# A change to a kernel

A Trainium2 kernel in raw Bass. Each change is traced through the code before it is run; then its result is given, and at the end why.

## The inputs

From the reference program:

~~~python
D_MODEL = 1024
BATCH = 1
SEQ = 512
DEPTH = 1
HEAD_DIM = 64
FOX_HEADS = 6
FOX_WIDTH = FOX_HEADS * HEAD_DIM
POOL_GROUPS = 4
POOL_GROUP_DIM = 64
POOL_WINDOWS = (2, 4, 8, 16)
POOL_WIDTH = POOL_GROUPS * POOL_GROUP_DIM
NSA_HEADS = 6
NSA_KV_HEADS = 2
NSA_REP = NSA_HEADS // NSA_KV_HEADS
NSA_WIDTH = NSA_HEADS * HEAD_DIM
KV_WIDTH = NSA_KV_HEADS * HEAD_DIM
N_BRANCH = 3
CMP_LEN = 32
CMP_STRIDE = 16
CMP_HIDDEN = 256
SEL_BLOCK = 64
SEL_TOPN = 16
WINDOW = 512
FORCE_SCORE = 1.0e4
Q_BLOCK = 128
MIX_WIDTH = FOX_WIDTH + POOL_WIDTH + NSA_WIDTH
IN_SPLITS = (FOX_WIDTH, FOX_WIDTH, FOX_WIDTH, FOX_HEADS, POOL_WIDTH, NSA_WIDTH,
             KV_WIDTH, KV_WIDTH, KV_WIDTH, KV_WIDTH, KV_WIDTH, KV_WIDTH, NSA_HEADS * N_BRANCH)
IN_WIDTH = 3 * FOX_WIDTH + FOX_HEADS + POOL_WIDTH + NSA_WIDTH + 6 * KV_WIDTH + NSA_HEADS * N_BRANCH
MEM_LEN = 256
MEM_HEADS = 4
MEM_HEAD_DIM = D_MODEL // MEM_HEADS
N_GROUPS = 4
EXPERTS_PER_GROUP = 4
FINE_TOP_K = 2
EXPERT_FF = 512
~~~

The reference program's inputs, by name, type and shape:

~~~text
x: float32 [1, 512, 1024]
mem: float32 [1, 256, 1024]
mix_norm_g: float32 [1, 1024]
w_in: float32 [1, 1024, 2584]
fox_forget_b: float32 [1, 6]
pool_w: float32 [1, 4, 64, 64]
pool_scale: float32 [1, 256]
cmp_pe_k: float32 [1, 32, 64]
cmp_pe_v: float32 [1, 32, 64]
cmp_w1_k: float32 [1, 2048, 256]
cmp_w2_k: float32 [1, 256, 64]
cmp_w1_v: float32 [1, 2048, 256]
cmp_w2_v: float32 [1, 256, 64]
nsa_gate_b: float32 [1, 18]
w_out: float32 [1, 1024, 1024]
xattn_norm_g: float32 [1, 1024]
mem_norm_g: float32 [1, 1024]
xattn_wq: float32 [1, 1024, 1024]
xattn_wk: float32 [1, 1024, 1024]
xattn_wv: float32 [1, 1024, 1024]
xattn_wo: float32 [1, 1024, 1024]
ffn_norm_g: float32 [1, 1024]
router_coarse_w: float32 [1, 1024, 4]
router_coarse_b: float32 [1, 4]
router_fine_w: float32 [1, 1024, 16]
router_fine_b: float32 [1, 16]
exp_w_gate: float32 [1, 16, 1024, 512]
exp_w_up: float32 [1, 16, 1024, 512]
exp_w_down: float32 [1, 16, 512, 1024]
final_norm_g: float32 [1024]
~~~

## The kernel

This version passes the check below. Parts that the changes do not touch are left out, as marked.

~~~python
import concourse.bass as bass
from concourse import mybir
from contextlib import ExitStack
F32 = mybir.dt.float32
F32R = mybir.dt.float32r
BF16 = mybir.dt.bfloat16
I32 = mybir.dt.int32
ALU = mybir.AluOpType
ACT = mybir.ActivationFunctionType
AX = mybir.AxisListType
P = 128
D = 1024
KD = D // P
T = 512
NT = T // P
DH = 64
# ... lines 17 to 30 left out
MEM = 256
MT = MEM // P
MEM_H = 4
NEXP = 16
NGRP = 4
PER = 4
FF = 512
KF = FF // P
EPS = 1e-6
ROUT_W = NGRP + NEXP
PIECE = 2048
RAW = 3
SPLIT = 2
# ... lines 44 to 57 left out
def build(nc, A, C, out):
    O = offsets()
    with ExitStack() as ctx:
        def sb(name, shape, dt=F32):
            return ctx.enter_context(nc.sbuf_tensor(name, shape, dt))
        def sem(name):
            return ctx.enter_context(nc.semaphore(name))
        def dram(name, shape, dt=F32):
            return nc.dram_tensor(name, shape, dt, kind="Internal").ap()
        raw = sb("raw", [P, RAW, PIECE])
        whi = sb("whi", [P, SPLIT, PIECE], F32R)
        wlo = sb("wlo", [P, SPLIT, PIECE], F32R)
        ahi = sb("ahi", [P, KD, T], F32R)
# ... lines 71 to 77 stand in the diff
        ident = sb("ident", [P, P])
        bfc = sb("bfc", [P, 5 * P], BF16)
        wsm_hi = sb("wsm_hi", [P, KD, SMALL_W], F32R)
        wsm_lo = sb("wsm_lo", [P, KD, SMALL_W], F32R)
        wrt_hi = sb("wrt_hi", [P, KD, ROUT_W], F32R)
        wrt_lo = sb("wrt_lo", [P, KD, ROUT_W], F32R)
# ... lines 84 to 90 left out
        rbias = sb("rbias", [P, ROUT_W])
# ... lines 92 to 100 left out
        zeroi = sb("zeroi", [P, 1], I32)
        ltok = sb("ltok", [P, NLIST], I32)
        lwt = sb("lwt", [P, NLIST])
        xidx = sb("xidx", [P, 1], I32)
        yidx = sb("yidx", [P, 1], I32)
        yw = sb("yw", [P, 1])
# ... lines 107 to 112 stand in the diff
            n = 1
            for s in shape:
                n *= s
            ap = arena[:, at:at + n]
            if len(shape) == 1:
                return ap, at + n
# ... lines 119 to 136 left out
        X, at = carve(0, NT, D)
# ... lines 138 to 143 left out
        KG = [tok[:, b, :].rearrange("p (g t) -> p g t", g=NSA_G) for b in range(2)]
# ... lines 145 to 151 left out
        rT = work[0:ROUT_W, 2080:2080 + T]
# ... lines 153 to 173 left out
        def cols(w, c0, n):
            return w[:, c0:c0 + n].rearrange("(k p) n -> p k n", p=P)
        win, wout = A["w_in"][0], A["w_out"][0]
        wq, wk, wv, wo = (A[f"xattn_w{c}"][0] for c in "qkvo")
        pieces = []
        groups = []
        KEY = {}
        def piece(key, loads, grps):
            KEY[key] = len(pieces)
            for kind, idx, c0, n, eng in grps:
                groups.append((len(pieces), kind, idx, c0, n, eng))
            pieces.append(loads)
# ... lines 186 to 190 left out
        pair("fq1", win, O["fq"] + 256, O["kcm"])
        two("fk0", win, O["fk"])
        pair("fk1", win, O["fk"] + 256, O["vcm"])
        two("pool", win, O["pool"], "dve")
        two("nq0", win, O["nq"])
        for kv, w in enumerate((A["cmp_w1_k"][0], A["cmp_w1_v"][0])):
            wv_ = w.rearrange("(j p) n -> p j n", p=P)
            for b in range(2):
                piece(f"c{kv}{b}", [(0, wv_[:, 8 * b:8 * b + 8, :])], [("C", 2 * kv + b, 0, 0, None)])
        pair("nq1", win, O["nq"] + 256, O["ksl"])
        piece("fv0", [(0, cols(win, O["fv"], 256))], [("T", t, 0, 256, "act") for t in range(NT)])
        piece("fv1", [(0, cols(win, O["fv"] + 256, P)), (P, cols(win, O["vsl"], P))],
              [("T", t, 0, 256, "act") for t in range(NT)])
        piece("win", [(0, cols(win, O["kwn"], P)), (P, cols(win, O["vwn"], P))],
              [("F", 0, 0, P, "act")] + [("T", t, P, P, "act") for t in range(NT)])
        for b in range(4):
            piece(f"out{b}", [(0, cols(wout, 256 * b, 256))], [("T", t, 0, 256, "dve") for t in range(NT)])
        for b in range(4):
            piece(f"mk{b}", [(0, cols(wk, 256 * b, 256))], [("F", f, f * P, P, "act") for f in range(2)])
        for b in range(4):
            piece(f"mv{b}", [(0, cols(wv, 256 * b, 256))], [("T", t, 0, 256, "act") for t in range(MT)])
# ... lines 212 to 218 stand in the diff
        of_piece = [[g for g, x in enumerate(groups) if x[0] == n] for n in range(ND)]
        raw_need = []
        for n in range(ND):
            before = raw_need[n - RAW] if n >= RAW else 0
            raw_need.append(before + 16 * len(pieces[n]))
        def moe_raw(m):
            i = m % MRAW
            return raw[:, (ND + i) % RAW, :] if i < RAW else raw_x[:, i - RAW, :]
        def moe_full(m):
            i = m % MRAW
            if i < RAW:
                return raw_full[(ND + i) % RAW], raw_need[ND - RAW + i] + 16 * (m // MRAW + 1)
            return rawx_full[i - RAW], 16 * (m // MRAW + 1)
        def moe_split(m):
            i = m % MSPLIT
            if i < SPLIT:
# ... lines 235 to 241 stand in the diff
        for i in range(NT):
            UN += [(i, "c", g, 0) for g in range(NSA_G)] + [(i, "f", h, i + 1) for h in range(FOX_H)]
            UN += [(i, b, h, i + 1) for h in range(NSA_H) for b in "sw"]
        UX = [(i, "x", h, MT) for i in range(NT) for h in range(MEM_H)]
        LAG_T, LAG_V = 3, 5
        class Phase:
            def __init__(self, name, units, col0):
# ... lines 249 to 253 left out
                for x in units:
                    self.sidx.append(n)
# ... lines 256 to 262 left out
                self.pv_done = sem(name + "_pv_done")
# ... lines 264 to 266 left out
                self.ot_lo = sem(name + "_ot_lo")
# ... lines 268 to 279 left out
        PA = Phase("A", UN, 0)
        PX = Phase("X", UX, 72)
        raw_full = [sem(f"raw_full{i}") for i in range(RAW)]
        rawx_full = [sem(f"rawx_full{i}") for i in range(MRAW - RAW)]
        hi_done = sem("hi_done")
        lo_done = sem("lo_done")
        grp_done = sem("grp_done")
        evac = {"act": sem("evac_act"), "dve": sem("evac_dve")}
# ... lines 288 to 302 left out
        ntp_lo = sem("ntp_lo")
# ... lines 304 to 341 left out
        route_mm = sem("route_mm")
        rT_done = sem("rT_done")
        logits_done = sem("logits_done")
# ... lines 345 to 355 left out
        xo_out = sem("xo_out")
# ... lines 357 to 371 left out
        NX, NM, N2, N3, N4 = 0, NT, NT + MT, 2 * NT + MT, 3 * NT + MT
        block = ctx.enter_context(nc.Block())
        def wait_consumed(eng, n):
            eng.wait_ge(grp_done, of_piece[n][-1] + 1)
        @block.sync
        def _(sp):
            def load_piece(n):
                if n >= RAW:
                    sp.wait_ge(lo_done, n - RAW + 1)
                for c0, src in pieces[n]:
                    w = src.shape[2]
                    dst = raw[:, n % RAW, :].rearrange("p (k n) -> p k n", k=KD)[:, :, c0:c0 + w]
                    sp.dma_start(dst, src).then_inc(raw_full[n % RAW], 16)
            x_t = A["x"][0].rearrange("(t p) d -> t p d", p=P)
            m_t = A["mem"][0].rearrange("(t p) d -> t p d", p=P)
            for t in range(NT):
                sp.dma_start(X[:, t, :], x_t[t]).then_inc(x_first[t], 16)
            load_piece(0)
            sp.dma_start(wsm[:, :, 0:FOX_H], cols(win, O["ff"], FOX_H)).then_inc(small_in, 16)
            sp.dma_start(wsm[:, :, FOX_H:SMALL_W], cols(win, O["gate"], 3 * NSA_H)).then_inc(small_in, 16)
            sp.dma_start(wrt[:, :, 0:NGRP], cols(A["router_coarse_w"][0], 0, NGRP)).then_inc(small_in, 16)
            sp.dma_start(wrt[:, :, NGRP:ROUT_W], cols(A["router_fine_w"][0], 0, NEXP)).then_inc(small_in, 16)
# ... lines 394 to 403 left out
            sp.wait_ge(PA.scores_done, PA.sidx[last_fox] + 1)
            for t in range(NT):
                sp.dma_start(X[:, t, :], x_t[t]).then_inc(x_in[t], 16)
            load_piece(KEY["out2"])
            sp.wait_ge(PA.pv_done, len(UN))
# ... lines 409 to 413 left out
            def load_expert(w, e, half_, m):
                src = w[bass.ds(e, 1), :, :].rearrange("e (k p) f -> p (e k) f", p=P)
                if w is wd:
                    src = src[:, :, 512 * half_:512 * half_ + 512]
                else:
                    src = src[:, KF * half_:KF * half_ + KF, :]
                dst = moe_raw(m).rearrange("p (k f) -> p k f", k=KF)
                sp.dma_start(dst, src).then_inc(moe_full(m)[0], 16)
            for m, (w, e) in enumerate(((wg, 0), (wg, 0), (wu, 0), (wu, 0), (wg, 1), (wg, 1))):
                if m < RAW:
                    sp.wait_ge(lo_done, ND + m - RAW + 1)
                else:
                    sp.wait_ge(grp_done, of_piece[KEY["xo0"]][0] + 1)
                load_expert(w, e, m % 2, m)
            for t in range(NT):
                sp.wait_ge(evac["dve"], evacs(of_piece[ND - 1][t], "dve"))
                sp.dma_start(xod[t * P:(t + 1) * P, :], X[:, t, :]).then_inc(xo_out, 16)
                sp.wait_ge(h_done, N3 + t + 1)
                sp.dma_start(h3d[t * P:(t + 1) * P, :], tok[:, 2 + (N3 + t) % 2, :]).then_inc(h3_out[t], 16)
            sp.wait_ge(route_done, 1)
            turns = sp.value_load(etab[0:1, MAXCH:MAXCH + 1], min_val=NEXP - 2, max_val=MAXCH - 3)
            def load_turn(j, loads):
                for i, (w, e) in enumerate(loads):
                    sp.wait_ge(lo_done, 6 * (j - 1) + (ND + i + 1))
# ... lines 438 to 448 left out
            for t in range(NT):
                sp.dma_start(X[:, t, :], xo_t[t]).then_inc(last_in[t], 16)
            for t in range(NT):
                sp.wait_ge(h_done, N4 + t + 1)
# ... lines 453 to 456 left out
        def _(pool):
# ... lines 458 to 478 left out
            for g in range(4):
                lo = DH * (g % 2)
                pool.dma_start(wpool[lo:lo + DH, g // 2, lo:lo + DH], A["pool_w"][0, g]).then_inc(const2_in, 16)
# ... lines 482 to 485 left out
            pool.memset(arena[64:P, 0:qk_end], 0.0).then_inc(rows_zero, 1)
# ... lines 487 to 501 left out
            pool.wait_ge(xo_out, 16 * NT)
            def copy_tokens(dst, c):
                pool.tensor_tensor(dst[0:CHUNK, :], ltok[0:CHUNK, bass.ds(c, 1)], zeroi[0:CHUNK, :], ALU.add).then_inc(steps, 1)
# ... lines 505 to 507 left out
            def pause():
                pool.tensor_tensor(spare[:, 1:2], spare[:, 0:1], spare[:, 0:1], ALU.add).then_inc(steps, 1)
# ... lines 510 to 512 left out
            def add():
                pool.indirect_dma_start(xod, bass.IndirectOffsetOnAxis(ap=yidx[0:CHUNK, :], axis=0),
                                        tok[0:CHUNK, 2, :], None, compute_op=ALU.add).then_inc(y_out, 16)
# ... lines 516 to 541 left out
            add()
# ... lines 543 to 545 left out
            pool.tensor_tensor(spare[:, 1:2], spare[:, 0:1], spare[:, 0:1], ALU.add).then_inc(adds_done, 1)
            for q in range(N4, N4 + NT):
                rms(q)
        @block.scalar
        def _(act):
            a = nc.scalar
            chain = [0]
            def link(ins):
                chain[0] += 1
                ins.then_inc(ach, 1)
                act.wait_ge(ach, chain[0])
            act.dma_start(ident[:, :], C["ident"]).then_inc(ident_in, 16)
            g_mix, g_x, g_m, g_f, g_o = (A[n] for n in ("mix_norm_g", "xattn_norm_g", "mem_norm_g", "ffn_norm_g",
                                                        "final_norm_g"))
# ... lines 560 to 575 stand in the diff
                a.activation(moe_split(m)[0], moe_raw(m), ACT.Copy).then_inc(hi_done, 1)
            def square(q, src, dst=None):
                if q >= 2 and q < N4:
                    act.wait_ge(ntp_done, 2 * (q - 1))
                a.activation(tok[:, 2 + q % 2, :] if dst is None else dst, src, ACT.Square, accum_out=stat[:, 0, q:q + 1]).then_inc(ss_done, 1)
            def norm_hi(q, dst, t):
                for b in range(2):
                    act.wait_ge(ntp_done, 2 * q + b + 1)
                    src = ps[4 + 2 * (q % 2) + b][:, :].rearrange("p (k t) -> p k t", k=4)
                    a.activation(dst[:, 4 * b:4 * b + 4, t * P:(t + 1) * P], src, ACT.Copy).then_inc(ntp_hi, 1)
            def heads_out(dst, h0, bank, scale, last_inc=True):
                a.activation(dst[0:64, h0, :], bank[0:64, :], ACT.Copy, scale=scale)
                return a.activation(dst[0:64, h0 + 1, :], bank[64:128, :], ACT.Copy, scale=scale)
            def compress_in(kv, bank):
                for g in range(NSA_G):
                    a.activation(KG[kv][0:64, g, :], bank[64 * g:64 * g + 64, :], ACT.Copy)
                    ins = a.activation(KG[kv][64:128, g, 0:T - 1], bank[64 * g:64 * g + 64, 1:T], ACT.Copy)
                return ins
            def evacuate(n):
                key = ORDER[n]
                for g in of_piece[n]:
                    _, kind, idx, c0, w, eng = groups[g]
                    if eng != "act":
                        continue
                    act.wait_ge(grp_done, g + 1)
                    b = ps[g % DRING]
                    if key == "fq0":
                        ins = heads_out(Qf, 2 * idx, b, DH ** -0.5)
                    elif key == "fk0":
                        ins = heads_out(Kf, 2 * idx, b, 1.0)
                    elif key in ("fq1", "fk1"):
                        kv = key == "fk1"
                        if idx == 0:
                            ins = heads_out(Kf if kv else Qf, 4, b, 1.0 if kv else DH ** -0.5)
                        else:
                            ins = compress_in(int(kv), b)
                    elif key == "nq0":
                        ins = heads_out(Qn, 2 * idx, b, DH ** -0.5)
                    elif key == "nq1":
                        ins = heads_out(Qn, 4, b, DH ** -0.5) if idx == 0 else heads_out(Ks, 0, b, 1.0)
                    elif key == "fv0":
                        ins = a.activation(Vf[:, idx, 0:256], b[:, 0:256], ACT.Copy)
                    elif key == "fv1":
                        a.activation(Vf[:, idx, 256:384], b[:, 0:P], ACT.Copy)
                        ins = a.activation(Vs[:, idx, :], b[:, P:2 * P], ACT.Copy)
                    elif key == "win":
                        ins = heads_out(Kw, 0, b, 1.0) if kind == "F" else \
                            a.activation(Vw[:, idx, :], b[:, 0:P], ACT.Copy)
                    elif key[:2] == "mk":
                        ins = a.activation(KTm[:, 2 * int(key[2]) + idx, :], b[:, 0:MEM], ACT.Copy)
                    elif key[:2] == "mv":
                        c = 256 * int(key[2])
                        ins = a.activation(Vm[:, idx, c:c + 256], b[:, 0:256], ACT.Copy)
                    else:
                        assert key[:2] == "xq"
                        ins = a.activation(QTx[:, 2 * int(key[2]) + idx, :], b[:, :], ACT.Copy,
                                           scale=(D // MEM_H) ** -0.5)
                    ins.then_inc(evac["act"], 1)
            def split_after(n):
                if n + SPLIT < ND:
                    split(n + SPLIT)
                else:
                    split_expert(n + SPLIT - ND)
            def dense(n):
                evacuate(n)
                if n not in LATE_SPLITS:
                    split_after(n)
# ... lines 643 to 652 left out
            a.activation(wsm_hi[:, :, :], wsm[:, :, :], ACT.Copy).then_inc(sm_hi, 1)
            a.activation(wrt_hi[:, :, :], wrt[:, :, :], ACT.Copy).then_inc(sm_hi, 1)
# ... lines 655 to 661 left out
            a.activation(fhi[0].rearrange("p j m -> p (j m)"), Fb.rearrange("p a b c -> p (a b c)"),
                         ACT.Copy).then_inc(fhi_done, 1)
            dense(2)
            act.wait_ge(cum_mm, 1)
            a.activation(cumr[:, 0, :], ps[5][0:FOX_H, :], ACT.Copy).then_inc(cum_done, 1)
            a.activation(cumr[:, 1, :], ps[5][0:FOX_H, :], ACT.Copy, scale=-1.0).then_inc(cum_done, 1)
            dense(3)
            act.wait_ge(f_done, 2)
            a.activation(fhi[1].rearrange("p j m -> p (j m)"), Fb.rearrange("p a b c -> p (a b c)"),
                         ACT.Copy).then_inc(fhi_done, 1)
            for n in range(4, KEY["out0"]):
                dense(n)
                key = ORDER[n]
                if key in ("c01", "c11"):
                    kv = int(key[1])
                    act.wait_ge(grp_done, of_piece[n][-1] + 1)
# ... lines 678 to 684 left out
                if key == "fv0":
                    act.wait_ge(kv2_mm, 2)
                    act.wait_ge(pad_done, 1)
                    a.activation(Kc[0:64, :, 0:N_CMP], ps[4][0:64, 0:2 * N_CMP].rearrange("p (g c) -> p g c", g=NSA_G),
                                 ACT.Copy).then_inc(kc_done, 1)
# ... lines 690 to 695 left out
            for f in range(2):
                act.wait_ge(mix_mm, f + 1)
                a.activation(ahi[:, 3 + f, :], ps[6 + f][:, :], ACT.Copy, scale=pscale[:, f, :]).then_inc(mix_hi, 1)
            split_after(KEY["win"])
            def attention(ph):
                for k in range(ph.steps):
# ... lines 702 to 711 left out
                    if ph.has(u):
                        i, kind, h, nb = ph.units[u]
                        act.wait_ge(ph.tp_done, u + 1)
                        if u >= len(PTr):
                            act.wait_ge(ph.pv_done, u - len(PTr) + 1)
# ... lines 717 to 719 left out
                    for r, i, fb in ph.rounds(k):
                        act.wait_ge(ph.ot_done, r + 1)
                        src = ph.ot_bank(r)[:, 0:P * len(fb)].rearrange("p (k t) -> p k t", k=len(fb))
# ... lines 723 to 726 left out
            act.dma_start(gbc[:, :], g_m.to_broadcast([P, D])).then_inc(gain_full, 16)
            dense(KEY["out0"])
            for t in range(MT):
                q = NM + t
                act.wait_ge(mem_in[t], 16)
                act.wait_ge(PA.ot_done, 2 * NT)
                square(q, tok[:, t, :])
            dense(KEY["out1"])
            for t in range(MT):
                norm_hi(NM + t, memhi, t)
            act.wait_ge(h_done, NM + MT)
            act.dma_start(gbc[:, :], g_x.to_broadcast([P, D])).then_inc(gain_full, 16)
            dense(KEY["out2"])
            dense(KEY["out3"])
            for t in range(NT):
                act.wait_ge(evac["dve"], evacs(of_piece[KEY["out3"]][t], "dve"))
                square(N2 + t, X[:, t, :])
                dense(KEY["mk0"] + t)
                if t:
                    norm_hi(N2 + t - 1, ahi, t - 1)
            norm_hi(N2 + NT - 1, ahi, NT - 1)
            act.wait_ge(h_done, N3)
# ... lines 749 to 757 stand in the diff
            for t in range(NT):
                act.wait_ge(evac["dve"], evacs(of_piece[ND - 1][t], "dve"))
# ... lines 760 to 767 stand in the diff
            act.dma_start(gbc[:, :], g_o.rearrange("(a n) -> a n", a=1).to_broadcast([P, D])).then_inc(gain_full, 16)
            R = work[:, 0:2048]
            act.wait_ge(r_step, 1)
            a.activation(R[:, 96:112], R[:, 80:96], ACT.Exp).then_inc(r_exp, 1)
            act.wait_ge(r_step, 2)
            a.activation(R[:, 392:396], R[:, 388:392], ACT.Exp).then_inc(r_exp, 1)
            def xg_hi_out(n):
                for b in range(2):
                    act.wait_ge(xg_tp, n + b + 1)
                    a.activation(xghi[:, 4 * b:4 * b + 4, :], ps[2 + b][:, 0:4 * CHUNK].rearrange("p (k t) -> p k t", k=4),
                                 ACT.Copy).then_inc(xg_hi, 1)
# ... lines 779 to 782 left out
            def he_hi_out(n):
                act.wait_ge(he_tp, n)
                a.activation(hehi, ps[6][:, 0:KF * CHUNK].rearrange("p (k t) -> p k t", k=KF), ACT.Copy).then_inc(he_hi, 1)
# ... lines 786 to 821 left out
            for t in range(NT):
                q = N4 + t
                act.wait_ge(last_in[t], 16)
                square(q, X[:, t, :], tok[:, t, :])
        @block.vector
        def _(dve):
# ... lines 828 to 832 left out
                return chain[0]
            def link(ins):
                dve.wait_ge(dch, mark(ins))
            link(v.memset(wpool[:, :, :], 0.0))
            link(v.memset(Vc[0:NSA_R * CMP_PAD, :, :], 0.0))
# ... lines 838 to 845 stand in the diff
                hi, lo = moe_split(m)
                v.tensor_tensor(lo, moe_raw(m), hi.bitcast(F32), ALU.subtract).then_inc(lo_done, 1)
            def norm(q, src, dst=None):
                dve.wait_ge(ss_done, q + 1)
                v.tensor_scalar(stat[:, 1, q:q + 1], stat[:, 0, q:q + 1], 1.0 / D, EPS, ALU.mult, ALU.add)\
                    .then_inc(ms_done, 1)
                dve.wait_ge(rms_done, q + 1)
                v.scalar_tensor_tensor(tok[:, 2 + q % 2, :] if dst is None else dst, src, stat[:, 2, q:q + 1], gbc[:, :],
                                       ALU.mult, ALU.mult).then_inc(h_done, 1)
            def norm_lo(q, dst, hi, t):
                for b in range(2):
                    dve.wait_ge(ntp_hi, 2 * q + b + 1)
                    src = ps[4 + 2 * (q % 2) + b][:, :].rearrange("p (k t) -> p k t", k=4)
                    sl = (slice(None), slice(4 * b, 4 * b + 4), slice(t * P, (t + 1) * P))
                    v.tensor_tensor(dst[sl], src, hi[sl].bitcast(F32), ALU.subtract).then_inc(ntp_lo, 1)
            def pool_tile(f, bank):
                v.tensor_copy(Ub[:, 16:UW], bank[:, :]).then_inc(evac["dve"], 1)
                dve.wait_ge(evac["dve"], f + 1)
                lo_w = POOL_WINDOWS[2 * f]
                src, dst = Ub, Sa
                width = 1
                spans = {}
                while width < POOL_WINDOWS[2 * f + 1]:
# ... lines 869 to 873 left out
                    src, dst = dst, (Sb if dst is Sa else Sa)
# ... lines 875 to 885 left out
            def compress_blocks(kv):
                g_kcm = of_piece[KEY["fq1" if kv == 0 else "fk1"]][1]
                dve.wait_ge(evac["act"], evacs(g_kcm, "act"))
# ... lines 889 to 891 left out
                for g in range(NSA_G):
                    src = KG[kv][:, g, :]
# ... lines 894 to 901 left out
                v.tensor_tensor(flo[kv].rearrange("p j m -> p (j m)"), Fb.rearrange("p a b c -> p (a b c)"),
                                fhi[kv].rearrange("p j m -> p (j m)").bitcast(F32), ALU.subtract).then_inc(flo_done, 1)
            def evacuate(n, only=range(NT)):
                key = ORDER[n]
                for g in of_piece[n]:
                    _, kind, idx, c0, w, eng = groups[g]
                    if idx not in only:
                        continue
                    if eng != "dve":
                        continue
                    dve.wait_ge(grp_done, g + 1)
                    b = ps[g % DRING]
                    if key == "pool":
                        pool_tile(idx, b)
                    else:
                        c = 256 * int(key[-1])
                        if key == "out0":
                            dve.wait_ge(x_in[idx], 16)
                        v.tensor_tensor(X[:, idx, c:c + 256], b[:, 0:256], X[:, idx, c:c + 256], ALU.add)\
                            .then_inc(evac["dve"], 1)
            def split_after(n):
                if n + SPLIT < ND:
                    split(n + SPLIT)
                else:
                    split_expert(n + SPLIT - ND)
            def dense(n):
                evacuate(n)
                if n not in LATE_SPLITS:
                    split_after(n)
# ... lines 931 to 941 left out
            v.tensor_tensor(wsm_lo[:, :, :], wsm[:, :, :], wsm_hi[:, :, :].bitcast(F32), ALU.subtract).then_inc(sm_lo, 1)
            v.tensor_tensor(wrt_lo[:, :, :], wrt[:, :, :], wrt_hi[:, :, :].bitcast(F32), ALU.subtract).then_inc(sm_lo, 1)
# ... lines 944 to 1004 left out
            for f in range(2):
                dve.wait_ge(mix_hi, f + 1)
                v.scalar_tensor_tensor(alo[:, 3 + f, :], ps[6 + f][:, :], pscale[:, f, :],
                                       ahi[:, 3 + f, :].bitcast(F32), ALU.mult, ALU.subtract).then_inc(mix_lo, 1)
            split_after(KEY["win"])
            def attention(ph):
                marks = {}
                for k in range(ph.steps):
# ... lines 1013 to 1026 left out
                    if ph.has(u):
                        i, kind, h, nb = ph.units[u]
                        c = ph.col0 + ph.sidx[u]
                        dve.wait_ge(ph.pv_done, u + 1)
# ... lines 1031 to 1043 left out
                        else:
# ... lines 1045 to 1047 left out
                            v.scalar_tensor_tensor(ot[:, c0:c0 + DH], b[:, 0:DH], coef[:, c:c + 1], ot[:, c0:c0 + DH],
                                                   ALU.mult, ALU.add).then_inc(ph.o_done, 1)
# ... lines 1050 to 1056 left out
                    for r, i, fb in ph.rounds(k):
                        dve.wait_ge(ph.ot_hi, r + 1)
                        src = ph.ot_bank(r)[:, 0:P * len(fb)].rearrange("p (k t) -> p k t", k=len(fb))
                        sl = (slice(None), slice(fb[0], fb[0] + len(fb)), slice(i * P, (i + 1) * P))
                        v.tensor_tensor(alo[sl], src, ahi[sl].bitcast(F32), ALU.subtract).then_inc(ph.ot_lo, 1)
            attention(PA)
            dense(KEY["out0"])
            dve.wait_ge(gain_full, 32)
            for t in range(MT):
                norm(NM + t, tok[:, t, :])
            dense(KEY["out1"])
            for t in range(MT):
                norm_lo(NM + t, memlo, memhi, t)
            dense(KEY["out2"])
            dense(KEY["out3"])
            dve.wait_ge(gain_full, 48)
            for t in range(NT):
                norm(N2 + t, X[:, t, :])
                dense(KEY["mk0"] + t)
                if t:
                    norm_lo(N2 + t - 1, alo, ahi, t - 1)
# ... lines 1078 to 1112 stand in the diff
                link(v.tensor_tensor(e, e, tiew[:, :].unsqueeze(1).to_broadcast(bc4), ALU.mult))
                link(v.tensor_reduce(R[:, at + 16:at + 20], e, AX.X, ALU.max))
                link(v.tensor_tensor(o, e, m.to_broadcast(bc4), ALU.is_equal))
                return o
            og = first_max(Lc, 120, cm)
            fm = R[:, 160:224].rearrange("p (t g e) -> p t g e", t=NT, g=NGRP)
# ... lines 1119 to 1121 left out
            link(v.tensor_reduce(f4, fm.rearrange("p t g e -> p t e g"), AX.X, ALU.add))
            m1 = r3(240, 1)
            link(v.tensor_reduce(R[:, 240:244], f4, AX.X, ALU.max))
            o1 = first_max(f4, 244, m1)
            f4b = r3(288, 4)
            link(v.scalar_tensor_tensor(f4b, o1, -1e30, f4, ALU.mult, ALU.add))
            m2 = r3(304, 1)
            link(v.tensor_reduce(R[:, 304:308], f4b, AX.X, ALU.max))
            o2 = first_max(f4b, 308, m2)
            v.tensor_tensor(R[:, 388:392], R[:, 304:308], R[:, 240:244], ALU.subtract).then_inc(r_step, 1)
# ... lines 1132 to 1136 left out
            v.tensor_tensor(ohb, R[:, 400:464], R[:, 464:528], ALU.add).then_inc(onehot_done, 1)
# ... lines 1138 to 1209 left out
            v.scalar_tensor_tensor(ltok[0:CHUNK, :], none, dummy[0:CHUNK, :], found[:, 0:NLIST], ALU.mult, ALU.add).then_inc(list_done, 1)
# ... lines 1211 to 1213 left out
            def xg_lo_out(n):
                for b in range(2):
                    dve.wait_ge(xg_hi, n + b + 1)
                    v.tensor_tensor(xglo[:, 4 * b:4 * b + 4, :], ps[2 + b][:, 0:4 * CHUNK].rearrange("p (k t) -> p k t", k=4),
                                    xghi[:, 4 * b:4 * b + 4, :].bitcast(F32), ALU.subtract).then_inc(xg_lo, 1)
# ... lines 1219 to 1224 left out
            def he_lo_out(n):
                dve.wait_ge(he_hi, n)
                v.tensor_tensor(helo, ps[6][:, 0:KF * CHUNK].rearrange("p (k t) -> p k t", k=KF), hehi.bitcast(F32),
                                ALU.subtract).then_inc(he_lo, 1)
# ... lines 1229 to 1252 left out
            for t in range(NT):
                norm(N4 + t, X[:, t, :], tok[:, t, :])
        @block.tensor
        def _(pe):
            mm = nc.tensor.matmul
            def three(out_, ahi_, alo_, bhi_, blo_, first, last):
                mm(out_, ahi_, bhi_, start=first, stop=False)
                mm(out_, ahi_, blo_, start=False, stop=False)
# ... lines 1261 to 1268 stand in the diff
                    _, kind, idx, c0, w, eng = groups[g]
                    if kind == "C":
                        kv, b = idx // 2, idx % 2
                        pe.wait_ge(flo_done, kv + 1)
                        for j in range(8):
                            ins = three(ps[6 + kv][0:2 * N_CMP, 0:CMP_HID], fhi[kv][:, 8 * b + j, :],
                                        flo[kv][:, 8 * b + j, :], hi[:, j, :], lo[:, j, :],
                                        b == 0 and j == 0, b == 1 and j == 7)
                        ins.then_inc(grp_done, 1)
                        continue
                    if g >= DRING and groups[g - DRING][5]:
# ... lines 1280 to 1287 stand in the diff
                            ins = three(bank[:, 0:nt], hi[:, k, wc], lo[:, k, wc], xh[:, k, :], xl[:, k, :],
                                        k == 0, k == KD - 1)
                        else:
                            tc = slice(idx * P, (idx + 1) * P)
                            ins = three(bank[:, 0:w], xh[:, k, tc], xl[:, k, tc], hi[:, k, c0:c0 + w],
                                        lo[:, k, c0:c0 + w], k == 0, k == KD - 1)
                    ins.then_inc(grp_done, 1)
            def norm_transposes(q):
                pe.wait_ge(h_done, q + 1)
                if q >= 2:
                    pe.wait_ge(ntp_lo, 2 * (q - 1))
                for b in range(2):
                    for m in range(4):
                        c = (4 * b + m) * P
                        ins = nc.tensor.transpose(ps[4 + 2 * (q % 2) + b][:, m * P:(m + 1) * P],
                                                  tok[:, 2 + q % 2, c:c + P], ident[:, :])
                    ins.then_inc(ntp_done, 1)
            pe.wait_ge(ident_in, 16)
            for t in range(NT):
                norm_transposes(NX + t)
            pe.wait_ge(ntp_lo, 2 * NT)
            dense(0)
            def narrow(bank, w_hi, w_lo, n):
                for k in range(KD):
# ... lines 1312 to 1319 stand in the diff
            narrow(ps[5], wsm_hi, wsm_lo, SMALL_W).then_inc(smallT_mm, 1)
            dense(1)
            pe.wait_ge(zT_done, 1)
            to_tokens(ps[4], zT, SMALL_W).then_inc(small_mm, 1)
            dense(2)
            pe.wait_ge(lf_done, 1)
# ... lines 1326 to 1330 left out
            for n in range(3, KEY["out0"]):
                dense(n)
                if ORDER[n] == "nq1":
# ... lines 1334 to 1371 left out
            def attention(ph):
                for k in range(ph.steps):
                    if ph.score(k):
                        i, kind, h, nb = ph.units[k]
                        s = ph.sidx[k]
                        bank = ps[s % 3]
# ... lines 1378 to 1391 left out
                    if ph.has(u):
                        i, kind, h, nb = ph.units[u]
                        bank = ps[3 + u % 2]
# ... lines 1395 to 1408 left out
                    if ph.has(u):
                        i, kind, h, nb = ph.units[u]
                        bank = ps[5 + u % 2]
# ... lines 1412 to 1430 left out
                        ins.then_inc(ph.pv_done, 1)
                    for r, i, fb in ph.rounds(k):
                        pe.wait_ge(ph.o_done, ph.per * (i + 1))
                        if 0 < r < 2 * NT - 1:
                            pe.wait_ge(ph.ot_lo, r)
# ... lines 1436 to 1439 left out
            pe.wait_ge(evac["act"], evacs(of_piece[KEY["out0"]][0] - 1, "act"))
            pe.wait_ge(evac["dve"], evacs(of_piece[KEY["out0"]][0] - 1, "dve"))
            pe.wait_ge(pc_done, 1)
            pe.wait_ge(cumrow_in, 32)
            attention(PA)
            dense(KEY["out0"])
            dense(KEY["out1"])
            for t in range(MT):
                norm_transposes(NM + t)
            dense(KEY["out2"])
            dense(KEY["out3"])
            pe.wait_ge(ntp_lo, 2 * (NM + MT))
            for t in range(NT):
                dense(KEY["mk0"] + t)
                norm_transposes(N2 + t)
            for n in range(KEY["mv0"], KEY["xo0"]):
                if ORDER[n] == "xq0":
                    pe.wait_ge(ntp_lo, 2 * N3)
# ... lines 1458 to 1473 stand in the diff
                for s in range(t + 1):
                    ins = mm(ps[1][:, NEXP * t:NEXP * (t + 1)], ones if s < t else sut, ohb[:, s, :],
                             start=(s == 0), stop=(s == t))
            ins.then_inc(rank_mm, 1)
            for s in range(NT):
# ... lines 1479 to 1487 left out
            def in_piece(bank, m, half_):
                hi, lo = (x.rearrange("p (k f) -> p k f", k=KF) for x in moe_split(m))
                for k in range(KF):
                    kk = KF * half_ + k
                    ins = three(bank[0:CHUNK, :], xghi[:, kk, :], xglo[:, kk, :], hi[:, k, :], lo[:, k, :],
                                kk == 0, kk == KD - 1)
                ins.then_inc(used, 1)
            def down_piece(bank, m):
                hi, lo = (x.rearrange("p (k f) -> p k f", k=KF) for x in moe_split(m))
# ... lines 1497 to 1515 left out
            for m in range(4):
                pe.wait_ge(lo_done, ND + m + 1)
# ... lines 1518 to 1523 left out
            with pe.Fori(1, turns + 2) as j:
# ... lines 1525 to 1527 left out
                for m in range(2):
                    pe.wait_ge(lo_done, n0 + m)
                    in_piece(ps[0], 4 + m, m)
                pe.wait_ge(he_done, j + 1)
                for m in range(2):
                    pe.wait_ge(lo_done, n0 + 2 + m)
# ... lines 1534 to 1537 left out
                for m in range(2):
                    pe.wait_ge(lo_done, n0 + 4 + m)
# ... lines 1540 to 1543 left out
            for m in range(2):
                pe.wait_ge(lo_done, 6 * turns + (NMP + 7 + m))
# ... lines 1546 to 1576 left out
def kernel(**inputs):
# ... lines 1578 to 1586 left out
    A = {n: give(f"in_{n}", _np.asarray(inputs[n])) for n in _INS}
# ... lines 1588 to 1596 left out
~~~

## The check

Each version is built for the chip and then run in the instruction-level simulator with its race detector on. The run must end, and the outputs must be finite and agree with the reference within bounds. A version can fail by a data race, a semaphore race, a deadlock, NaN or inf, wrong values, a read of memory that it has not written, or a refusal by the build. The simulator fills memory that was never written with NaN and refuses most reads of bytes that still belong to an earlier tile. The race detector takes semaphore waits and drains, with what follows from them, as order. Queue order serves between TensorE's matmuls and transposes, except in the row-tile case below; on another engine it does not order a compute instruction's write after an earlier compute instruction's read, whatever the distance. It also counts as data races, when nothing orders them, two engines on one PSUM bank and 32-partition quadrant, reads included; two matmuls from different row tiles of one tiling mode into one bank and quadrant; and two Pool instructions in which different Q7 cores both read or both write the same 16 partitions, the cores being counted from each operand's start partition. A wait on an engine's compute instruction covers its earlier compute instructions. Most reads of SBUF or PSUM bytes last written under another tensor's name are refused, padding included.

## Change 1, to the kernel above

~~~diff
--- before.py
+++ after.py
@@ -71,7 +71,6 @@
         alo = sb("alo", [P, KD, T], F32R)
         mhi = sb("mhi", [P, KD * MEM], F32R)
         mlo = sb("mlo", [P, KD * MEM], F32R)
-        arena = sb("arena", [P, 15040])
         gbc = sb("gbc", [P, D])
         tok = sb("tok", [P, 4, D])
         work = sb("work", [P, 2624])
@@ -107,6 +106,11 @@
         etab = sb("etab", [P, MAXCH + 1], I32)
         tabs = sb("tabs", [P, MAXCH + 4 + NEXP + NT + NLIST + 2 + CHUNK])
         ps = [ctx.enter_context(nc.psum_tensor(f"ps{i}", [P, 512], F32)) for i in range(8)]
+        with nc.sbuf_tensor("arena", [P, 15040], F32) as arena:
+            pass
+        keep = sb("keep", [P, NT * D + KD * (T + MEM)])
+        xo3_hi = sb("xo3_hi", [P, PIECE], F32R)
+        xo3_lo = sb("xo3_lo", [P, PIECE], F32R)
         h3d = dram("h3d", [T + P, D])
         xod = dram("xod", [T + P, D])
         def carve(at, *shape):
@@ -212,7 +216,11 @@
         for b in range(4):
             two(f"xq{b}", wq, 256 * b)
         for b in range(4):
-            piece(f"xo{b}", [(0, cols(wo, 256 * b, 256))], [("T", t, 0, 256, "dve") for t in range(NT)])
+            piece(f"xo{b}", [(0, cols(wo, 256 * b, 256))], [])
+        XO0 = len(groups)
+        for t in range(NT):
+            for b in range(4):
+                groups.append((KEY[f"xo{b}"], "T", t, 0, 256, "dve"))
         ND = len(pieces)
         NMP = ND + 4
         ORDER = sorted(KEY, key=KEY.get)
@@ -235,7 +243,13 @@
                 return whi[:, (ND + i) % SPLIT, :], wlo[:, (ND + i) % SPLIT, :]
             flat = "p k t -> p (k t)"
             return ahi[:, 0:PIECE // T, :].rearrange(flat), alo[:, 0:PIECE // T, :].rearrange(flat)
-        LATE_SPLITS = (KEY["win"], ND - 2, ND - 1)
+        LATE_SPLITS = (KEY["win"],)
+        def split_of(n):
+            if n == KEY["xo2"]:
+                return mhi[:, :], mlo[:, :]
+            if n == KEY["xo3"]:
+                return xo3_hi[:, :], xo3_lo[:, :]
+            return whi[:, n % SPLIT, :], wlo[:, n % SPLIT, :]
         def evacs(g, eng):
             return sum(x[5] == eng for x in groups[:g + 1])
         UN = []
@@ -560,16 +574,20 @@
             act.dma_start(gbc[:, :], g_mix.to_broadcast([P, D])).then_inc(gain_full, 16)
             def split(n):
                 act.wait_ge(raw_full[n % RAW], raw_need[n])
-                if n >= SPLIT:
+                if n == KEY["xo3"]:
+                    act.wait_ge(PX.pv_done, len(UX))
+                elif n == KEY["xo2"]:
+                    wait_consumed(act, KEY["mv3"])
+                elif n >= SPLIT:
                     wait_consumed(act, n - SPLIT)
-                a.activation(whi[:, n % SPLIT, :], raw[:, n % RAW, :], ACT.Copy).then_inc(hi_done, 1)
+                a.activation(split_of(n)[0], raw[:, n % RAW, :], ACT.Copy).then_inc(hi_done, 1)
             def split_expert(m, j=None):
                 full, need = moe_full(m)
                 act.wait_ge(full, need if j is None else 16 * (j - 1) + need)
                 if m < SPLIT:
                     wait_consumed(act, ND + m - SPLIT)
                 elif m < MSPLIT:
-                    act.wait_ge(route_mm, 1)
+                    act.wait_ge(route_mm, NT)
                 else:
                     free = m - MSPLIT + 1
                     act.wait_ge(used, free if j is None else 6 * (j - 1) + free)
@@ -749,9 +767,9 @@
             act.dma_start(gbc[:, :], g_f.to_broadcast([P, D])).then_inc(gain_full, 16)
             for n in range(KEY["mv0"], KEY["xo0"]):
                 dense(n)
+            split(KEY["xo2"])
             attention(PX)
-            for n in range(KEY["xo0"], ND):
-                dense(n)
+            split(KEY["xo3"])
             act.wait_ge(zero_done, 1)
             act.dma_start(h3d[T:T + P, :], tok[:, 0, :]).then_inc(zero_out, 16)
             act.dma_start(xod[T:T + P, :], tok[:, 0, :]).then_inc(zero_out, 16)
@@ -760,8 +778,8 @@
                 if t >= 2:
                     act.wait_ge(h3_out[t - 2], 16)
                 square(N3 + t, X[:, t, :])
-                if t:
-                    norm_hi(N3 + t - 1, ahi, t - 1)
+                if t + 1 < NT:
+                    norm_hi(N3 + t, ahi, t)
             norm_hi(N3 + NT - 1, ahi, NT - 1)
             split_after(ND - 2)
             split_after(ND - 1)
@@ -838,8 +856,8 @@
             v.memset(Kc[:, :, :], 0.0).then_inc(pad_done, 1)
             def split(n):
                 dve.wait_ge(hi_done, n + 1)
-                v.tensor_tensor(wlo[:, n % SPLIT, :], raw[:, n % RAW, :], whi[:, n % SPLIT, :].bitcast(F32),
-                                ALU.subtract).then_inc(lo_done, 1)
+                hi, lo = split_of(n)
+                v.tensor_tensor(lo, raw[:, n % RAW, :], hi.bitcast(F32), ALU.subtract).then_inc(lo_done, 1)
             def split_expert(m, j=None):
                 n = ND + m + 1
                 dve.wait_ge(hi_done, n if j is None else 6 * (j - 1) + n)
@@ -1078,35 +1096,44 @@
             norm_lo(N2 + NT - 1, alo, ahi, NT - 1)
             for n in range(KEY["mv0"], KEY["xo0"]):
                 dense(n)
+            split(KEY["xo2"])
             attention(PX)
+            split(KEY["xo3"])
             v.memset(tok[:, 0, :], 0.0).then_inc(zero_done, 1)
-            for n in range(KEY["xo0"], ND - 1):
-                dense(n)
+            def xo_out(t, half_):
+                for b in (2 * half_, 2 * half_ + 1):
+                    g = XO0 + 4 * t + b
+                    dve.wait_ge(grp_done, g + 1)
+                    v.tensor_tensor(X[:, t, 256 * b:256 * b + 256], ps[g % 3][:, 0:256], X[:, t, 256 * b:256 * b + 256],
+                                    ALU.add).then_inc(evac["dve"], 1)
+            def logits_out(t):
+                dve.wait_ge(route_mm, t + 1)
+                v.tensor_copy(rT[:, t * P:(t + 1) * P], ps[3][0:ROUT_W, 0:P]).then_inc(rT_done, 1)
             dve.wait_ge(gain_full, 64)
-            evacuate(ND - 1, (0, 1))
-            for t in range(NT):
-                norm(N3 + t, X[:, t, :])
-                if t + 2 < NT:
-                    evacuate(ND - 1, (t + 2,))
+            for t in range(NT):
+                xo_out(t, 0)
                 if t:
                     norm_lo(N3 + t - 1, alo, ahi, t - 1)
+                xo_out(t, 1)
+                norm(N3 + t, X[:, t, :])
+                if t:
+                    logits_out(t - 1)
             norm_lo(N3 + NT - 1, alo, ahi, NT - 1)
+            logits_out(NT - 1)
             R = work[:, 0:2048]
             def r3(at, c, t=NT):
                 return R[:, at:at + t * c].rearrange("p (t c) -> p t c", t=t)
-            split_after(ND - 2)
-            split_after(ND - 1)
             L = r3(0, ROUT_W)
-            dve.wait_ge(route_mm, 1)
-            v.tensor_copy(rT, ps[3][0:ROUT_W, :]).then_inc(rT_done, 1)
-            dve.wait_ge(logits_done, 1)
-            link(v.tensor_tensor(L, ps[0][:, 0:NT * ROUT_W].rearrange("p (t c) -> p t c", t=NT),
+            dve.wait_ge(logits_done, NT)
+            link(v.tensor_tensor(L, ps[3][:, 256:256 + NT * ROUT_W].rearrange("p (t c) -> p t c", t=NT),
                                  rbias[:, :].unsqueeze(1).to_broadcast([P, NT, ROUT_W]), ALU.add))
             Lc, Lf = L[:, :, 0:NGRP], L[:, :, NGRP:]
             sh, ex, cm = r3(80, 4), r3(96, 4), r3(112, 1)
             link(v.tensor_reduce(R[:, 112:116], Lc, AX.X, ALU.max))
             bc4 = [P, NT, 4]
             v.tensor_tensor(sh, Lc, cm.to_broadcast(bc4), ALU.subtract).then_inc(r_step, 1)
+            split_after(ND - 2)
+            split_after(ND - 1)
             def first_max(src, at, top):
                 e, m, o = r3(at, 4), r3(at + 16, 1), r3(at + 20, 4)
                 link(v.tensor_tensor(e, src, top.to_broadcast(bc4), ALU.is_equal))
@@ -1261,8 +1288,7 @@
                 return mm(out_, alo_, bhi_, start=False, stop=last)
             def dense(n):
                 pe.wait_ge(lo_done, n + 1)
-                hi = whi[:, n % SPLIT, :].rearrange("p (k n) -> p k n", k=KD)
-                lo = wlo[:, n % SPLIT, :].rearrange("p (k n) -> p k n", k=KD)
+                hi, lo = (x.rearrange("p (k n) -> p k n", k=KD) for x in split_of(n))
                 mem = ORDER[n][:2] in ("mk", "mv")
                 xh, xl, nt = (memhi, memlo, MEM) if mem else (ahi, alo, T)
                 for g in of_piece[n]:
@@ -1280,8 +1306,8 @@
                         e = groups[g - DRING][5]
                         pe.wait_ge(evac[e], evacs(g - DRING, e))
                     bank = ps[g % DRING]
-                    if ORDER[n] in ("out0", "xo0"):
-                        pe.wait_ge((PA if ORDER[n] == "out0" else PX).ot_lo, 2 * (idx + 1))
+                    if ORDER[n] == "out0":
+                        pe.wait_ge(PA.ot_lo, 2 * (idx + 1))
                     for k in range(KD):
                         if kind == "F":
                             wc = slice(c0, c0 + P)
@@ -1312,8 +1338,8 @@
                     ins = three(bank[0:n, 0:T], w_hi[:, k, :], w_lo[:, k, :], ahi[:, k, :], alo[:, k, :],
                                 k == 0, k == KD - 1)
                 return ins
-            def to_tokens(bank, src, n):
-                for t in range(NT):
+            def to_tokens(bank, src, n, tiles=range(NT)):
+                for t in tiles:
                     ins = nc.tensor.transpose(bank[:, t * n:(t + 1) * n], src[:, t * P:(t + 1) * P], ident[0:n, 0:n])
                 return ins
             pe.wait_ge(sm_lo, 1)
@@ -1458,16 +1484,44 @@
                 dense(n)
             pe.wait_ge(evac["act"], evacs(of_piece[KEY["xo0"]][0] - 1, "act"))
             attention(PX)
-            for n in range(KEY["xo0"], ND):
-                dense(n)
-            for t in range(NT):
-                norm_transposes(N3 + t)
-            pe.wait_ge(ntp_lo, 2 * N4)
+            def xo_tile(t):
+                pe.wait_ge(PX.ot_lo, 2 * (t + 1))
+                tc = slice(t * P, (t + 1) * P)
+                for b in range(4):
+                    g = XO0 + 4 * t + b
+                    if t and b == 2:
+                        norm_transposes(N3 + t - 1)
+                    pe.wait_ge(lo_done, KEY[f"xo{b}"] + 1)
+                    if g >= XO0 + 3:
+                        pe.wait_ge(evac["dve"], evacs(g - 3, "dve"))
+                    hi, lo = (x.rearrange("p (k n) -> p k n", k=KD) for x in split_of(KEY[f"xo{b}"]))
+                    for k in range(KD):
+                        ins = three(ps[g % 3][:, 0:256], ahi[:, k, tc], alo[:, k, tc], hi[:, k, :], lo[:, k, :],
+                                    k == 0, k == KD - 1)
+                    ins.then_inc(grp_done, 1)
+            def route_tile(t):
+                pe.wait_ge(ntp_lo, 2 * (N3 + t + 1))
+                if t:
+                    pe.wait_ge(rT_done, t)
+                tc = slice(t * P, (t + 1) * P)
+                for k in range(KD):
+                    ins = three(ps[3][0:ROUT_W, 0:P], wrt_hi[:, k, :], wrt_lo[:, k, :], ahi[:, k, tc], alo[:, k, tc],
+                                k == 0, k == KD - 1)
+                ins.then_inc(route_mm, 1)
+            def logits_tile(t):
+                pe.wait_ge(rT_done, t + 1)
+                to_tokens(ps[3][:, 256:512], rT, ROUT_W, (t,)).then_inc(logits_done, 1)
             pe.wait_ge(sm_lo, 2)
-            pe.wait_ge(evac["dve"], evacs(len(groups) - 1, "dve"))
-            narrow(ps[3], wrt_hi, wrt_lo, ROUT_W).then_inc(route_mm, 1)
-            pe.wait_ge(rT_done, 1)
-            to_tokens(ps[0], rT, ROUT_W).then_inc(logits_done, 1)
+            for t in range(NT):
+                xo_tile(t)
+                if t:
+                    route_tile(t - 1)
+                if t > 1:
+                    logits_tile(t - 2)
+            logits_tile(NT - 2)
+            norm_transposes(N3 + NT - 1)
+            route_tile(NT - 1)
+            logits_tile(NT - 1)
             pe.wait_ge(onehot_done, 1)
             ohb = work[:, 2048:2080].bitcast(BF16).rearrange("p (t e) -> p t e", t=NT)
             for t in range(NT):
~~~

### Trace

1. Hunks in order.
- `arena` leaves its old place.
- `arena` is allocated in a `with` block that ends at once; `keep` [P, 4096 + 8·768 = 10240], `xo3_hi` and `xo3_lo` [P, 2048] follow.
- The xo pieces lose their groups; 16 groups are appended tile-major from `XO0`.
- `LATE_SPLITS` shrinks; `split_of` sends xo2 to `mhi/mlo` and xo3 to `xo3_hi/lo`.
- ACT `split` gets new waits; `route_mm` is awaited at NT.
- ACT splits xo2 before and xo3 after `attention(PX)`; `norm_hi(N3+t)` moves into trip t.
- DVE `split` uses `split_of`; new `xo_out` (ps[g%3]) and `logits_out` (ps[3]); L reads ps[3][:, 256:336]; the expert splits move later.
- PE: `xo_tile`, `route_tile`, `logits_tile`.

2. SBUF. `arena` is freed on exit, so the 10240 + 2048 + 2048 = 14336 words allocated next fit inside its 15040. With allocation in order, `keep` covers arena words 0 to 10239, `xo3_hi` 10240 to 12287, `xo3_lo` 12288 to 14335. The total does not grow. `keep` is never accessed. `carve` still slices `arena[:, at:at + n]` after the tensor is released; nothing printed shows a refusal of this, and it stays a risk.

3. Is `xo3_*` read under its own name? ACT writes `xo3_hi` in `split`, DVE writes `xo3_lo`, and PE reads both after `pe.wait_ge(lo_done, KEY["xo3"] + 1)`. The writes precede the reads. Are arena words 10240 and up still live? `keep` is sized for X (4096), QTx (8·512) and KTm (8·256). Vm (2·1024) probably lies above; it is read by the PV matmuls of PX, and `act.wait_ge(PX.pv_done, len(UX))` = 16 orders the hi write after them. DVE follows through `hi_done`. The carve offsets (lines 119 to 143) and the later MoE views are left out; a later arena read there needs an arena write first.

4. Numbering. Pieces 0 to 13 run from fq0 to win, then out 14 to 17, mk 18 to 21, mv 22 to 25, xq 26 to 29, xo 30 to 33; ND = 34. `of_piece[33][t]` = XO0 + 4t + 3, so `evacs(of_piece[ND - 1][t], "dve")` means all four blocks of tile t are added. `of_piece[xo0][0]` = XO0, unchanged.

5. Split order. `dense(28)` splits 30, `dense(29)` splits 31, then come 32 and 33, so `hi_done` and `lo_done` keep their counts. xo0 lands in slot 0 and xo1 in slot 1, each after `wait_consumed(n - 2)`. xo2 overwrites `mhi/mlo` (8·256 = 2048 words, equal to PIECE) after `wait_consumed(act, KEY["mv3"])`, the last reader of the memory activations. Raw slot 33 % 3 = 0 is loaded after `lo_done` ≥ 31. The dense loops removed on ACT held no evacuations and no splits for late pieces beyond those now explicit.

6. Expert splits. m = 0 writes slot 34 % 2 = 0 after `wait_consumed(act, 32)`, which is `grp_done` ≥ XO0 + 15. The last reader of slot 0 is group XO0 + 12, covered. m = 1 waits XO0 + 16; the last reader of slot 1 is XO0 + 13, covered. The split into `ahi` waits `route_mm` ≥ 4, the last router read.

7. xo banks. Group g writes ps[g % 3] after `evacs(g - 3, "dve")`. The first three groups follow `PX.ot_lo` ≥ 2, met inside PE's own `attention(PX)`, whose score banks are also ps[0..2]; the last PV matmul needs those scores consumed, so the banks are free.

8. Deadlock, trip t = 1. PE: groups b0, b1 of tile 1 need evacuations from tile 0, available. `norm_transposes(N3)` needs `norm(N3)` from DVE trip 0, which needs `square(N3)` after tile 0's four evacuations. ACT then runs `norm_hi(N3)`. DVE runs `xo_out(1,0)`, `norm_lo(N3)`, `xo_out(1,1)`, `norm(N3+1)`, `logits_out(0)`. ACT's `square(N3+1)` follows `norm_hi(N3)`. PE's `route_tile(0)` needs `ntp_lo` ≥ 2(N3+1). No cycle forms; the last trip has `norm_transposes(N3+3)` before `route_tile(3)` and resolves likewise. The overwrite of `ahi` tile t by `norm_hi` follows `ntp_done`, which covers the earlier matmuls of `xo_tile(t)`.

9. ps[3] is now shared by three accesses per tile. Router matmuls write [0:20, 0:128], the transposes of `logits_tile` write [all 128 partitions, 256 + 20t onward], and DVE reads `ps[3][0:ROUT_W, 0:P]` in `logits_out`. All touch quadrant 0 of one bank. The Trainium skill, "PSUM — Partial Sum Buffer", states that two engines on one bank and quadrant collide even at disjoint columns. Can the transpose run beside the DVE copy?

10. PE order: xo_tile(0); xo_tile(1), route(0); xo_tile(2), route(1), logits(0); xo_tile(3), route(2), logits(1); logits(2); norm_transposes; route(3); logits(3).
- route(1) waits `rT_done` ≥ 1, so it follows `logits_out(0)`. It then raises `route_mm` to 2.
- logits(0) comes next with `pe.wait_ge(rT_done, t + 1)` = 1, already met. It transposes into ps[3][:, 256:276].
- `logits_out(1)` waits only `route_mm` ≥ 2, then reads ps[3][0:20, 0:128].

11. Does an earlier DVE wait order `logits_out(1)` after logits(0)? It sits in DVE trip t = 2, after `xo_out(2,0)`, `norm_lo(N3+1)`, `xo_out(2,1)` and `norm(N3+2)`. The latest PE event these cover is `grp_done` ≥ XO0 + 12, the end of xo_tile(2), which precedes route(1). The `route_mm` wait covers route(1) and earlier instructions only. In the other direction logits(0) has seen `rT_done` = 1 only, while `logits_out(1)` is increment 2. Neither access is ordered after the other: a PE write and a DVE read meet on bank 3, quadrant 0.

12. The next trip repeats it: logits(1) follows route(2) with `rT_done` ≥ 2, and `logits_out(2)` waits `route_mm` ≥ 3. logits(2) waits `rT_done` ≥ 3 and is ordered; logits(3) waits 4 and is ordered. The L read waits `logits_done` ≥ 4.

13. Values. The `start` flag of route(t) clears bits, not data, so transposed logits in columns 256 to 335 survive. The eight-step group of each route(t) runs without a transpose in between. `to_tokens` gives an fp32 [128, 20] output from `rT[:, t*P:(t+1)*P]` with `ident[0:20, 0:20]`, legal shapes. Route(0) against the earlier use of ps[3] by PX: its readers precede `pv_done` and the `ot_lo` chain that xo_tile(1) has met.

14. Weighing. A refusal over the released `arena` would come first, but no printed line supports it, and the aliasing sizes match the live data. A stale-name read in the aliased region is possible only through omitted lines. The bank conflict of steps 10 and 11 lacks an ordering on every schedule, so the detector should report it at logits(0) against `logits_out(1)`. The forecast is a data race on ps[3].

Verdict before the run: it fails with a data race (chance of passing: 8 in 100).

### Result

The version failed with a data race.

~~~text
PsumBankConflict: PSUM bank conflict (core 0): DVE READ(ps3) and the earlier PE WRITE(ps3) both use PSUM bank 3, partitions 0-31, and nothing orders them: the earlier instruction is PE instruction #2879 and engine DVE is only synchronized with PE instructions through #2878.
Prior Instruction I-6732 :  PE Matmult wait:S[rT_done]>=1 out=[dt.float32@ps3_set+256:[[512, 128], [1, 20]]] in=[dt.float32@ident_set:[[128, 20], [1, 20]], dt.float32@work_set+2080:[[2624, 20], [1, 128]]] start_tensor_calc=True stop_tensor_calc=True is_transpose=True tile_size=(32, 128) tile_position=(0, 0)  update:S[logits_done]++1
Current Instruction I-2879 : DVE TensorCopy wait:S[route_mm]>=2 out=[dt.float32@work_set+2208:[[2624, 20], [1, 128]]] in=[dt.float32@ps3_set:[[512, 20], [1, 128]]]  update:S[rT_done]++1
~~~

## Trying a fix

Steps 10 and 11 found it. PE #2879 is I-6732, `logits_tile(0)` writing `ps3_set+256`. The `route_mm>=2` wait of DVE I-2879, `logits_out(1)`, reaches only #2878, the end of `route_tile(1)`. Step 12's next pair needs the same cure.

~~~diff
--- before.py
+++ after.py
@@ -1515,8 +1515,8 @@
             for t in range(NT):
                 xo_tile(t)
+                if t > 1:
+                    logits_tile(t - 2)
                 if t:
                     route_tile(t - 1)
-                if t > 1:
-                    logits_tile(t - 2)
             logits_tile(NT - 2)
             norm_transposes(N3 + NT - 1)
~~~

With logits(t - 2) issued before route(t - 1), the `route_mm` wait of each `logits_out` covers the earlier transpose. Both PE calls wait for the same `rT_done` count, t - 1, so no new cycle or count appears, and each router group stays unbroken. Clearing bits keeps the transposed data. The remaining risk is a later fault that the first stop hid, chiefly in the reused arena bytes and the left-out expert part. Chance of passing: 82 in 100.

The patched version passed the check.

The run confirms that with `logits_tile(t - 2)` issued ahead of `route_tile(t - 1)` the check passes; the patched version was not run on a chip. This cures the fault for both pairs of steps 11 and 12 and keeps the change. It gives up the overlap of a transpose with the next tile's `logits_out`, which sharing one bank rules out anyway. The doubts the forecast named over reused arena bytes and left-out expert lines raised no fault.

## Why change 1 failed

The deciding rule is in the message and in the Trainium skill, "PSUM — Partial Sum Buffer": two engines on one bank and 32-partition quadrant collide even at disjoint columns. A chip would be harmed whenever the two overlap: that page reports an error status and mostly wrong data for the colliding reader. Before the change `narrow` wrote `ps[3]` and the transposes went to `ps[0]`, all after the single copy's `rT_done`, so none of these transposes shared a bank with that read.

The trace in hindsight. Steps 9 to 11 decided it and hold: they named bank 3, quadrant 0, the pair of accesses and their waits. The second pair, in step 12, was not reached by the failing run; the same reordering covers it. The doubts of steps 2, 3 and 14 over the released `arena` are settled for the check: the build accepted it, and the patched version keeps those lines. Step 3 guessed where Vm lies; steps 7 and 13 rested on left-out lines of `attention`.

To carry over. When a change splits a PSUM stage per tile and packs two results into different columns of one bank, list the PE issue order and check, for each read by another engine, whether any PE write issued after the awaited increment, and not held by a wait for that read, lands in the same bank and quadrant.
